# A change to a kernel

A Trainium2 kernel in Tile. Each change is traced through the code before it is run; then its result is given, and at the end why.

## The inputs

From the reference program:

~~~python
D_MODEL = 1024
BATCH = 1
SEQ = 256
DEPTH = 2
CTX_LEN = 256
GRID_W = 64
N_HEADS = 16
HEAD_DIM = D_MODEL // N_HEADS
D_FF = 2816
N_MIXERS = 2
NA_KH_MAX = 8
NA_KW = 16
NA_QC = 16
NA_KBW = 2 * NA_KW
CONV_W = 3
ROPE_BASE = 10000.0
N_MOD = 9
N_NA_LAYERS = (DEPTH + N_MIXERS - 1) // N_MIXERS
N_CONV_LAYERS = DEPTH // N_MIXERS
DN_ALPHA = (2.0 * DEPTH) ** 0.25
DN_BETA = (8.0 * DEPTH) ** -0.25
LN_EPS = 1e-6
kernel_name = "hybrid_natten_shortconv_deepnorm_dit"
_drawn_inputs = setup_inputs
def setup_inputs(seed: int = 0) -> dict:
    key = jax.random.key(seed)
    ks = jax.random.split(key, 16)
    D, F = D_MODEL, D_FF
    def nrm(k, shape, s):
        return jax.random.normal(k, shape, jnp.float32) * s
    return {
        "x": nrm(ks[0], (BATCH, SEQ, D), 1.0),
        "c": nrm(ks[1], (BATCH, D), 1.0),
        "ctx": nrm(ks[2], (BATCH, CTX_LEN, D), 1.0),
        "c_ctx": nrm(ks[3], (D,), 1.0),
        "ada_w": nrm(ks[4], (DEPTH, D, N_MOD * D), 0.5 * D ** -0.5),
        "ada_b": nrm(ks[5], (DEPTH, N_MOD * D), 0.02),
        "ln_g": 1.0 + nrm(ks[6], (DEPTH, 3, D), 0.02),
        "ln_b": nrm(ks[7], (DEPTH, 3, D), 0.02),
        "ffn_w_in": nrm(ks[8], (DEPTH, 2, D, 2 * F), D ** -0.5),
        "ffn_w_out": nrm(ks[9], (DEPTH, 2, F, D), DN_BETA * F ** -0.5),
        "na_w_qkv": nrm(ks[10], (N_NA_LAYERS, D, 3 * D), D ** -0.5),
        "na_w_out": nrm(ks[11], (N_NA_LAYERS, D, D), DN_BETA * D ** -0.5),
        "na_rpb": nrm(ks[12], (N_NA_LAYERS, N_HEADS, 2 * NA_KH_MAX - 1, 2 * NA_KW - 1), 0.1),
        "sc_w_in": nrm(ks[13], (N_CONV_LAYERS, D, 3 * D), D ** -0.5),
        "sc_conv": nrm(ks[14], (N_CONV_LAYERS, CONV_W, D), CONV_W ** -0.5),
        "sc_w_out": nrm(ks[15], (N_CONV_LAYERS, D, D), DN_BETA * D ** -0.5),
    }
def setup_inputs(seed=0):
    import zlib
    import numpy as np
    out = dict(_drawn_inputs(seed))
    spreads = {}
    factors = {'ctx': 200.0, 'ada_b': 4.438, 'na_rpb': 64.0, 'c_ctx': 8.0}
    for name, (base, spread) in spreads.items():
        noise = np.random.default_rng([zlib.crc32(name.encode()), seed]).standard_normal(out[name].shape)
        drawn = base * np.exp(spread * noise) if base else spread * noise
        out[name] = jnp.asarray(drawn.astype(out[name].dtype))
    for name, factor in factors.items():
        out[name] = (out[name] * factor).astype(out[name].dtype)
    return out
~~~

## The kernel

This version passes the check below.

~~~python
from contextlib import ExitStack
from itertools import islice
import concourse.bass as bass
import concourse.tile as tile
from concourse import mybir
from concourse.masks import make_identity
from concourse._compat import with_exitstack
F32 = mybir.dt.float32
F32R = mybir.dt.float32r
AF = mybir.ActivationFunctionType
ALU = mybir.AluOpType
AX = mybir.AxisListType
PSUM = bass.MemoryType.PSUM
P = 128
D = 1024
FF = 2816
KC = D // P
NH = 16
HD = 64
ALPHA = float((2.0 * 2) ** 0.25)
EPS = 1e-6
NP = FF // 256
UK = 2
KU = KC // UK
UN = UK * 512
NACT = 38
S2 = 7
WB = (4, 5, 5)
PB = {"mm": 3, "at": 3, "tp": 2}
W_EARLY = 60
ADA_LATE = 100
LN_EARLY = 60
LEAD = 6
XAT = 1
A_LAG = 2
A_PRE = 2
R0 = 2.4
R1 = 2.9
R2 = 2.1
R3 = 1.0
LN_LAG = 5
G_LAG = 3
@with_exitstack
def backbone_kernel(
    ctx: ExitStack,
    tc: tile.TileContext,
    x, c, ctxt, c_ctx, ada_w, ada_b, ln_g, ln_b,
    ffn_w_in, ffn_w_out, na_w_qkv, na_w_out, na_rpb_rev,
    sc_w_in, sc_conv, sc_w_out, rope_tab, win_mask, out,
):
    nc = tc.nc
    sync = nc.sync
    cp = ctx.enter_context(tc.tile_pool(name="cp", bufs=1))
    wp = ctx.enter_context(tc.tile_pool(name="wp", bufs=3))
    ap = ctx.enter_context(tc.tile_pool(name="ap", bufs=NACT))
    sp = ctx.enter_context(tc.tile_pool(name="sp", bufs=2))
    pp = ctx.enter_context(tc.tile_pool(name="pp", bufs=4, space=PSUM))
    ctx.enter_context(tc.manual_schedule(engines={mybir.EngineType.PE}))
    phase = tc.tile_pool(name="ph0", bufs=1)
    hp = phase.__enter__()
    uid = [0]
    w_early = [0]
    ext = [0, 0]
    ada_late = [0]
    def nm(s):
        uid[0] += 1
        return f"{s}_{uid[0]}"
    def act(dt=F32, s="a"):
        return ap.tile([P, 512], dt, tag="act", name=nm(s))
    def bank(tag, s):
        return pp.tile([P, 512], F32, tag=tag, bufs=PB[tag], name=nm(s))
    def mmb(s="mm", t=0):
        return bank("at" if t % 2 else "mm", s)
    def tpb(s="tp"):
        return bank("tp", s)
    def split(src, hi, lo):
        nc.scalar.activation(hi, src, AF.Copy)
        nc.vector.tensor_tensor(out=lo, in0=src, in1=hi.bitcast(F32), op=ALU.subtract)
    clock = [0]
    waiting = []
    background = [None, 0.0, 0.0]
    class Late:
        def __init__(self, n, fn):
            self.due, self.fn, self.val, self.done = clock[0] + n, fn, None, False
            waiting.append(self)
        def get(self):
            if not self.done:
                self.done = True
                waiting.remove(self)
                self.val = self.fn()
            return self.val
    def settle():
        while waiting:
            waiting[0].get()
    def bg_step():
        with tc.high_priority(offset=-ada_late[0]):
            if next(background[0], 0) == 0:
                background[0] = None
    def tick(n=1):
        clock[0] += n
        for w in [w for w in waiting if w.due <= clock[0]]:
            w.get()
        background[2] += background[1] * n
        while background[0] is not None and background[2] >= 1:
            background[2] -= 1
            bg_step()
    def set_background(gen, rate):
        background[:] = [gen, rate, 0.0]
    def drain():
        while background[0] is not None:
            bg_step()
    def mmu(ps, ops, first, last):
        n = len(ops)
        for i, (lh, ll, rh, rl) in enumerate(ops):
            nc.tensor.matmul(ps, lh, rh, start=first and i == 0, stop=False)
            nc.tensor.matmul(ps, lh, rl, start=False, stop=False)
        for i, (lh, ll, rh, rl) in enumerate(ops):
            nc.tensor.matmul(ps, ll, rh, start=False, stop=last and i == n - 1)
    def wunit(srcs, kn, s):
        raw = wp.tile([P, UN], F32, tag="wr", bufs=WB[0], name=nm(s + "r"))
        ext[1] += 1
        if ext[0] and ext[1] % 8 in (2, 5, 7):
            hi = hp.tile([P, UN], F32R, tag="whx", bufs=3, name=nm(s + "h"))
            lo = hp.tile([P, UN], F32R, tag="wlx", bufs=3, name=nm(s + "l"))
        else:
            hi = wp.tile([P, UN], F32R, tag="wh", bufs=WB[1], name=nm(s + "h"))
            lo = wp.tile([P, UN], F32R, tag="wl", bufs=WB[2], name=nm(s + "l"))
        rv, hv, lv = (t[:, :kn * 512].rearrange("p (a b) -> p a b", a=kn) for t in (raw, hi, lo))
        with tc.high_priority(offset=w_early[0]):
            for src, c in srcs:
                sync.dma_start(rv[:, :, c:c + src.shape[2]], src)
            split(raw[:, :kn * 512], hi[:, :kn * 512], lo[:, :kn * 512])
        return hv, lv
    def wrows(w, r0, n, c0, s):
        src = w[r0:r0 + n * P, c0:c0 + 512].rearrange("(k p) n -> p k n", p=P)
        return wunit([(src, 0)], n, s)
    def wpair(w, u, c0, c1, s):
        if c1 == c0 + 256:
            return wrows(w, u * UK * P, UK, c0, s)
        src = w[u * UK * P:(u + 1) * UK * P, :].rearrange("(k p) n -> p k n", p=P)
        return wunit([(src[:, :, c0:c0 + 256], 0), (src[:, :, c1:c1 + 256], 256)], UK, s)
    ident = cp.tile([P, P], F32, tag="ident", name="ident")
    make_identity(nc, ident)
    lnc = cp.tile([P, 2], F32, tag="lnc", name="lnc")
    nc.gpsimd.memset(lnc[:, 0:1], EPS)
    nc.gpsimd.memset(lnc[:, 1:2], -0.5)
    cst = cp.tile([P, KC, 32], F32, tag="cst", name="cst")
    nc.vector.memset(cst, 0.0)
    warm = cp.tile([1, 1], F32, tag="warm", name="warm")
    nc.gpsimd.memset(warm, 0.0)
    nc.scalar.activation(warm, warm, AF.Silu)
    crow = cp.tile([16, P], F32, tag="crow", name="crow")
    sync.dma_start(crow[0:8], c[0].rearrange("(a b) -> a b", b=P))
    sync.dma_start(crow[8:16], c_ctx.rearrange("(a b) -> a b", b=P))
    pt = tpb("ctp")
    nc.tensor.transpose(pt[:, 0:16], crow, ident[0:16, 0:16])
    nc.scalar.activation(cst[:, :, 0:2], pt[:, 0:16].rearrange("p (v k) -> p k v", v=2), AF.Silu)
    ones = cp.tile([P, 32], F32, tag="ones", name="ones")
    nc.vector.memset(ones, 1.0)
    sel = cp.tile([P, 4], F32, tag="sel", name="sel")
    idv = ident.rearrange("p (o m e) -> p o m e", o=2, m=2)
    nc.vector.tensor_tensor(out=sel.rearrange("p (m v) -> p m v", m=2), in0=idv[:, 0, :, 0:2],
                            in1=idv[:, 1, :, 0:2], op=ALU.add)
    win_sb = cp.tile([P, 64], F32, tag="wmask", name="wmask")
    rope = cp.tile([P, 2, 4, HD], F32, tag="rope", name="rope")
    scr = [tc.dram_tile([2, 9 * D], F32, name=f"scr{i}") for i in range(2)]
    xscr = tc.dram_tile([2 * P, D], F32, name="xscr")
    bscr = tc.dram_tile([NH, 64, 7, 64], F32, name="bscr")
    def ada(vecs):
        acc = {}
        for l, m in dict.fromkeys((l, m) for l, m, _ in vecs):
            for k in range(KC):
                w = hp.tile([P, D], F32, tag="ar", bufs=3, name=nm("ar"))
                sync.dma_start(w, ada_w[l, k * P:(k + 1) * P, m * D:(m + 1) * D])
                for i, vec in enumerate(vecs):
                    if vec[:2] != (l, m):
                        continue
                    if k == 0:
                        acc[i] = [hp.tile([P, 512], F32, tag="acc", bufs=4, name=nm("acc")) for _ in range(2)]
                    sc = cst[:, k, vec[2]:vec[2] + 1]
                    for h in range(2):
                        src, a = w[:, h * 512:(h + 1) * 512], acc[i][h]
                        if k == 0:
                            nc.vector.tensor_scalar(a, src, sc, None, op0=ALU.mult)
                        else:
                            nc.vector.scalar_tensor_tensor(out=a, in0=src, scalar=sc, in1=a,
                                                           op0=ALU.mult, op1=ALU.add)
                yield 1
        n = 2 * len(vecs)
        bt = hp.tile([P, 512], F32, tag="adab", name=nm("adab"))
        for i, (l, m, v) in enumerate(vecs):
            sync.dma_start(bt[64 * i:64 * i + 64],
                           bass.AP(ada_b.tensor, ada_b.offset + (l * 9 + m) * D, [[512, 2], [0, 32], [1, 512]]))
        yield 1
        yield 1
        yield 1
        rows = hp.tile([P, 512], F32, tag="adar", name=nm("adar"))
        ps = tpb("ada")
        for i in range(len(vecs)):
            for h in range(2):
                j = 2 * i + h
                nc.tensor.matmul(ps[32 * j:32 * j + 32, :], ones, acc[i][h], start=True, stop=True)
        nc.vector.tensor_tensor(out=rows[:32 * n], in0=ps[:32 * n], in1=bt[:32 * n], op=ALU.add)
        for i, (l, m, v) in enumerate(vecs):
            sync.dma_start(scr[l][v, m * D:(m + 1) * D].rearrange("(a b) -> a b", b=512),
                           rows[64 * i:64 * i + 64:32, :])
        yield 1
    def stream(*groups):
        for g in groups:
            yield from ada(g)
    def row_bc(src, half, s, pool=None):
        t = pool(s) if pool else act(F32, s)
        sync.dma_start(t, bass.AP(src.tensor, src.offset + half * 512, [[0, P], [1, 512]]))
        return t
    def mod_rows(l, m, s):
        return [row_bc(scr[l][0, m * D:(m + 1) * D], h, s) for h in range(2)]
    def ln_rows(l, i, pool=None):
        return ([row_bc(ln_g[l, i], h, "lng", pool) for h in range(2)],
                [row_bc(ln_b[l, i], h, "lnb", pool) for h in range(2)])
    def fold_cols(l, v, m, ln):
        r = sp.tile([32, P], F32, tag="mrow", bufs=2, name=nm("mrow"))
        for i, src in enumerate((scr[l][v, (m + 1) * D:(m + 2) * D], scr[l][v, m * D:(m + 1) * D],
                                 ln_g[ln[0], ln[1]], ln_b[ln[0], ln[1]])):
            sync.dma_start(r[8 * i:8 * i + 8], src.rearrange("(a b) -> a b", b=P))
        def rest():
            ps = tpb("mcT")
            nc.tensor.transpose(ps[:, 0:32], r, ident[0:32, 0:32])
            c = sp.tile([P, 6, KC], F32, tag="gcol", bufs=2, name=nm("gcol"))
            nc.vector.tensor_copy(c[:, 0:4].rearrange("p a b -> p (a b)"), ps[:, 0:32])
            nc.vector.scalar_tensor_tensor(out=c[:, 4], in0=c[:, 0], scalar=1.0, in1=c[:, 2], op0=ALU.add, op1=ALU.mult)
            nc.vector.scalar_tensor_tensor(out=c[:, 5], in0=c[:, 0], scalar=1.0, in1=c[:, 3], op0=ALU.add, op1=ALU.mult)
            nc.vector.tensor_tensor(out=c[:, 5], in0=c[:, 5], in1=c[:, 1], op=ALU.add)
            return c[:, 4], c[:, 5]
        return Late(6, rest)
    def residual(ps, xt, gate, wgt, alpha, stats=None):
        t = sp.tile([P, 512], F32, tag="tmp", bufs=3, name=nm("res"))
        nc.vector.scalar_tensor_tensor(out=t, in0=ps, scalar=wgt, in1=gate, op0=ALU.mult, op1=ALU.mult)
        if alpha is None:
            nc.vector.tensor_tensor(out=xt, in0=xt, in1=t, op=ALU.add)
        else:
            nc.vector.scalar_tensor_tensor(out=xt, in0=xt, scalar=alpha, in1=t, op0=ALU.mult, op1=ALU.add)
        if stats is not None:
            nc.vector.bn_stats(stats, xt)
    def stat_tile():
        return sp.tile([P, 2, 6], F32, tag="stats", bufs=6, name=nm("st"))
    def finish_stats(st):
        mv = sp.tile([P, 2], F32, tag="mv", bufs=6, name=nm("mv"))
        nc.vector.bn_aggr(mv, st)
        rs = sp.tile([P, 1], F32, tag="rs", bufs=6, name=nm("rs"))
        nc.gpsimd.tensor_tensor(out=rs, in0=mv[:, 1:2], in1=lnc[:, 0:1], op=ALU.add)
        nc.gpsimd.tensor_tensor(out=rs, in0=rs, in1=lnc[:, 1:2], op=ALU.pow)
        return mv, rs
    def modulated(z, mv, rs, GB, lag):
        for h in range(2):
            nc.vector.tensor_scalar(z[h], z[h], mv[:, 0:1], rs, op0=ALU.subtract, op1=ALU.mult)
        def rest():
            G, B = GB.get()
            res = []
            for h in range(2):
                ps = tpb("hT")
                for k in range(4):
                    nc.tensor.transpose(ps[:, k * P:(k + 1) * P], z[h][:, k * P:(k + 1) * P], ident)
                t = sp.tile([P, 512], F32, tag="s2", bufs=S2, name=nm("h"))
                with tc.high_priority(offset=LN_EARLY):
                    for k in range(4):
                        nc.scalar.activation(t[:, k * P:(k + 1) * P], ps[:, k * P:(k + 1) * P], AF.Identity,
                                             bias=B[:, 4 * h + k:4 * h + k + 1], scale=G[:, 4 * h + k:4 * h + k + 1])
                    hi, lo = act(F32R, "hTh"), act(F32R, "hTl")
                    split(t, hi, lo)
                res.append((hi, lo))
            return res
        return Late(lag, rest)
    def hsl(hT, k):
        hi, lo = hT.get()[k // 4]
        s = (k % 4) * P
        return hi[:, s:s + P], lo[:, s:s + P]
    def lead_in(np):
        r = range(KU)
        o = [(0, 0, u) for u in r] + [(0, 1, u) for u in r[:2]] + [(1, 0, u) for u in r] + [(1, 1, u) for u in r[:2]]
        o += [(t, 1, u) for u in r[2:] for t in range(2)]
        return o + [(t, p, u) for p in range(2, np) for u in r for t in range(2)]
    def panels(cols, w, hTs, order, done, s):
        units, banks = {}, {}
        for t, p, u in order:
            if (p, u) not in units:
                units[p, u] = wpair(w, u, *cols[p], s)
            if (t, p) not in banks:
                banks[t, p] = mmb(s, t)
            hi, lo = units[p, u]
            ops = [(*hsl(hTs[t], UK * u + i), hi[:, i], lo[:, i]) for i in range(UK)]
            mmu(banks[t, p], ops, u == 0, u == KU - 1)
            if u == KU - 1:
                done(p, t, banks.pop((t, p)))
            yield
            tick()
    def run(gen):
        for _ in gen:
            pass
    def gated(func, finish, s):
        part, res = {}, []
        def done(p, t, bk):
            g = sp.tile([P, 256], F32, tag="s2", bufs=S2, name=nm("sil"))
            nc.scalar.activation(g, bk[:, 0:256], func)
            nc.vector.tensor_tensor(out=g, in0=g, in1=bk[:, 256:512], op=ALU.mult)
            part[p, t] = g
            if t == 1:
                def rest():
                    ps = tpb(s)
                    for i in range(2):
                        g = part.pop((p, i))
                        for j in range(2):
                            nc.tensor.transpose(ps[:, j * 256 + i * P:j * 256 + (i + 1) * P], g[:, j * P:(j + 1) * P], ident)
                    return finish(p, ps)
                res.append(Late(G_LAG, rest))
        return done, res
    def order_skew(nu):
        u = [(n, i) for n in range(2) for i in range(nu)]
        o = []
        for i in range(len(u) + LEAD):
            if i < len(u):
                o.append((0, *u[i]))
            if i >= LEAD:
                o.append((1, *u[i - LEAD]))
        return o
    def order_late(nu):
        e = nu - 1
        banks = ((0, 0), (0, 1), (1, 0))
        o = [(t, n, u) for t, n in banks for u in range(e - 1)]
        o += [(t, n, u) for u in (e - 1, e) for t, n in banks]
        return o + [(1, 1, u) for u in range(nu)]
    def out_gemm(w, lhs, nk, order, evac, s, wrow0=0):
        nu = -(-nk // UK)
        units, banks = {}, {}
        for t, n, u in order:
            k0, kn = u * UK, min(UK, nk - u * UK)
            if (n, u) not in units:
                units[n, u] = wrows(w, wrow0 + k0 * P, kn, n * 512, s)
            if (t, n) not in banks:
                banks[t, n] = mmb(s, t)
            hi, lo = units[n, u]
            mmu(banks[t, n], [(*lhs(k0 + i, t), hi[:, i], lo[:, i]) for i in range(kn)], u == 0, u == nu - 1)
            if u == nu - 1:
                with tc.high_priority(offset=LN_EARLY):
                    evac(t, n, banks[t, n])
            yield
            tick()
    w_in, w_out = ffn_w_in[0, 0], ffn_w_out[0, 0]
    ab0 = [hp.tile([P, 512], F32, tag="acc", bufs=4, name=nm("ab0")) for _ in range(2)]
    for h in range(2):
        nc.vector.memset(ab0[h], 0.0)
        sync.dma_start(ab0[h][0:64], bass.AP(ada_b.tensor, ada_b.offset + h * 512, [[D, 2], [0, 32], [1, 512]]))
    xt = []
    for t in range(4):
        if t < 2:
            xt.append([act(F32, "x") for _ in range(2)])
        else:
            big = hp.tile([P, 2, 512], F32, tag="pt", bufs=4, name=nm("xc"))
            xt.append([big[:, 0], big[:, 1]])
    mcol = cp.tile([P, KC, 2, 2], F32, tag="mcol", name="mcol")
    hT0 = []
    def start_quarter(q):
        ps = tpb("ada")
        for k2 in range(KC // 2):
            w = hp.tile([P, D], F32, tag="ar", bufs=3, name=nm("ar")).rearrange("p (k m c) -> p k m c", k=2, m=2)
            for i in range(2):
                k = 2 * k2 + i
                sync.dma_start(w[:, i], bass.AP(ada_w.tensor, ada_w.offset + k * P * 9 * D + q * 256,
                                                [[9 * D, P], [D, 2], [1, 256]]))
            for j in range(4):
                i, m = j // 2, j % 2
                nc.tensor.matmul(ps[32 * j:32 * j + 32, 0:256], cst[:, 2 * k2 + i, :], w[:, i, m, :],
                                 start=(k2 == 0), stop=(k2 == KC // 2 - 1))
            if k2 % 2:
                yield
            if k2 == XAT:
                for t in range(4):
                    src = x[0] if t < 2 else ctxt[0]
                    sync.dma_start(xt[t][q // 2][:, (q % 2) * 256:(q % 2 + 1) * 256],
                                   src[(t % 2) * P:(t % 2 + 1) * P, q * 256:(q + 1) * 256])
        rows = sp.tile([P, 256], F32, tag="s2", bufs=S2, name=nm("rows"))
        nc.vector.tensor_tensor(out=rows, in0=ps[:, 0:256], in1=ab0[q // 2][:, (q % 2) * 256:(q % 2 + 1) * 256], op=ALU.add)
        def xT(k):
            px = tpb("xT")
            for t in range(4):
                nc.tensor.transpose(px[:, t * P:(t + 1) * P], xt[t][k // 4][:, (k % 4) * P:(k % 4 + 1) * P], ident)
            return px
        def mod(k, px):
            t = sp.tile([P, 512], F32, tag="s2", bufs=S2, name=nm("h"))
            for v in range(2):
                nc.vector.tensor_scalar(t[:, v * 256:(v + 1) * 256], px[:, v * 256:(v + 1) * 256],
                                        mcol[:, k, 1, v:v + 1], mcol[:, k, 0, v:v + 1], op0=ALU.mult, op1=ALU.add)
            hi, lo = act(F32R, "h0h"), act(F32R, "h0l")
            split(t, hi, lo)
            hT0.append((hi, lo))
        px = xT(2 * q)
        yield
        pc = tpb("mc")
        for i in range(2):
            nc.tensor.matmul(pc[:, 4 * i:4 * i + 4], rows[:, i * P:(i + 1) * P], sel, start=True, stop=True)
        pv = pc[:, 0:8].rearrange("p (k m v) -> p k m v", k=2, m=2)
        nc.vector.tensor_copy(mcol[:, 2 * q:2 * q + 2, 0, :], pv[:, :, 0, :])
        nc.vector.tensor_scalar(mcol[:, 2 * q:2 * q + 2, 1, :], pv[:, :, 1, :], 1.0, None, op0=ALU.add)
        mod(2 * q, px)
        yield
        mod(2 * q + 1, xT(2 * q + 1))
        yield
    def f0_mm(ps, units, j, z, ks):
        s = slice(z * 256 + j * P, z * 256 + (j + 1) * P)
        for k in ks:
            hi, lo = units[k // UK]
            lh, ll = hi[:, k % UK, s], lo[:, k % UK, s]
            nc.tensor.matmul(ps, lh, hT0[k][0], start=(k == 0), stop=False)
            nc.tensor.matmul(ps, lh, hT0[k][1], start=False, stop=False)
            nc.tensor.matmul(ps, ll, hT0[k][0], start=False, stop=(k == KC - 1))
    def f0_gate(bk):
        t = sp.tile([P, 512], F32, tag="s2", bufs=S2, name=nm("sil0"))
        nc.scalar.activation(t, bk[0], AF.Silu)
        nc.vector.tensor_tensor(out=t, in0=t, in1=bk[1], op=ALU.mult)
        hi, lo = act(F32R, "gh"), act(F32R, "gl")
        split(t, hi, lo)
        return hi, lo
    def w1(p, us=range(KU)):
        return [wpair(w_in, u, p * 256, FF + p * 256, "w1") for u in us]
    def bias_scratch():
        wm = win_sb.unsqueeze(1).to_broadcast([P, 7, 64])
        for h2 in range(NH // 2):
            raw = sp.tile([P, 7, 64], F32, tag="s2", bufs=S2, name=nm("braw"))
            for i in range(2):
                sync.dma_start(raw[64 * i:64 * i + 64],
                               bass.AP(na_rpb_rev.tensor, na_rpb_rev.offset + (2 * h2 + i) * 465 + 4 * 31 - 48,
                                       [[1, 64], [31, 7], [1, 64]]))
            bt = sp.tile([P, 7, 64], F32, tag="s2", bufs=S2, name=nm("bprep"))
            nc.vector.tensor_tensor(out=bt, in0=raw[:, :, ::-1], in1=wm, op=ALU.add)
            sync.dma_start(bscr[2 * h2:2 * h2 + 2].rearrange("h c a b -> (h c) a b"), bt)
    u0, u1 = [], []
    b0 = [[mmb("f0", z) for z in range(2)] for _ in range(2)]
    b1 = [mmb("f0", z) for z in range(2)]
    run(start_quarter(0))
    for q in range(4):
        nxt = start_quarter(q + 1) if q < 3 else iter(())
        u0 += w1(0, [q])
        u1 += w1(1, [q])
        ks = (2 * q, 2 * q + 1)
        for bk, un, j, z in [(b0[j][z], u0, j, z) for j in range(2) for z in range(2)] + [(b1[z], u1, 0, z) for z in range(2)]:
            f0_mm(bk, un, j, z, ks)
            next(nxt, 0)
        run(nxt)
    sync.dma_start(win_sb, win_mask)
    sync.dma_start(rope, rope_tab.rearrange("(t p) a b -> p t a b", p=P))
    w_early[0] = W_EARLY
    set_background(stream([(0, 2, 0), (0, 2, 1)], [(0, 3, 0), (0, 3, 1)], [(0, 4, 0), (0, 4, 1)],
                          [(0, 5, 0), (0, 6, 0)], [(0, 7, 0), (0, 8, 0)], [(1, 0, 0)]), 0.45)
    ada_late[0] = 0
    stats, gates, hTs = {}, [], {}
    GB = None
    parts = ((0, 4), (4, 8), (8, NP))
    for fh, (p0, p1) in enumerate(parts):
        gT = []
        for p in range(p0, p1):
            units = u0 if p == 0 else u1 if p == 1 else w1(p)
            for j in range(2):
                if p == 0:
                    bk = b0[j]
                elif p == 1 and j == 0:
                    bk = b1
                else:
                    bk = []
                    for z in range(2):
                        bk.append(mmb("f0", z))
                        for k in range(0, KC, 2):
                            f0_mm(bk[z], units, j, z, (k, k + 1))
                            tick()
                gT.append(f0_gate(bk))
        if fh == 0:
            bias_scratch()
            for v in range(2):
                big = hp.tile([P, 2, 512], F32, tag="pt", bufs=4, name=nm("gate"))
                sync.dma_start(big.rearrange("p a b -> p (a b)"),
                               bass.AP(scr[0].tensor, scr[0][v, 2 * D:3 * D].offset, [[0, P], [1, D]]))
                gates.append([big[:, 0], big[:, 1]])
            background[1] = 0.4
            ada_late[0] = ADA_LATE
        def evac(t, n, bank, fh=fh):
            if fh < 2:
                residual(bank, xt[t][n], gates[t // 2][n], 0.5, None if fh else ALPHA)
                return
            if n == 0:
                stats[t] = stat_tile()
            residual(bank, xt[t][n], gates[t // 2][n], 0.5, None, stats[t][:, n])
            if n == 1:
                mv, rs = finish_stats(stats[t])
                hTs[t] = modulated(xt[t], mv, rs, GB[t // 2], LN_LAG + (1 if t else 0))
        if fh == 2:
            drain()
            GB = [fold_cols(0, v, 3, (0, 0)) for v in range(2)]
        nk = 2 * (p1 - p0)
        order = [(t, n, u) for n in range(2) for t in range(4) for u in range(nk // UK)]
        run(out_gemm(w_out, lambda k, t: (gT[k][0][:, t * P:(t + 1) * P], gT[k][1][:, t * P:(t + 1) * P]),
                     nk, order, evac, "w2", wrow0=p0 * 256))
    def s2t(s):
        return sp.tile([P, 512], F32, tag="s2", bufs=S2, name=nm(s))
    def new_x(l, i, pool=None):
        lnr = ln_rows(l, i, pool)
        for t in range(2):
            for h in range(2):
                nc.vector.tensor_tensor(out=xt[t][h], in0=xt[t][h], in1=lnr[0][h], op=ALU.mult)
                nc.vector.tensor_tensor(out=xt[t][h], in0=xt[t][h], in1=lnr[1][h], op=ALU.add)
    def sub_end(w, lhs, nk, l, i, gm, wgt, nxt, s, order):
        gate = mod_rows(l, gm, "gate")
        lnr = None if nxt else ln_rows(l, i)
        GB = fold_cols(nxt[0], 0, nxt[1], (l, i)) if nxt else None
        st, hTs = {}, [None, None]
        def evac(t, n, bank):
            if n == 0:
                st[t] = stat_tile()
            residual(bank, xt[t][n], gate[n], wgt, ALPHA, st[t][:, n])
            if n == 1:
                mv, rs = finish_stats(st[t])
                if nxt:
                    hTs[t] = modulated(xt[t], mv, rs, GB, LN_LAG + t)
                else:
                    for h in range(2):
                        nc.vector.scalar_tensor_tensor(out=xt[t][h], in0=xt[t][h], scalar=mv[:, 0:1], in1=lnr[0][h],
                                                       op0=ALU.subtract, op1=ALU.mult)
                    for h in range(2):
                        nc.vector.scalar_tensor_tensor(out=xt[t][h], in0=xt[t][h], scalar=rs, in1=lnr[1][h],
                                                       op0=ALU.mult, op1=ALU.add)
                        sync.dma_start(out[0, t * P:(t + 1) * P, h * 512:(h + 1) * 512], xt[t][h])
        return out_gemm(w, lhs, nk, order, evac, s), hTs, (lambda: new_x(l, i))
    def lhs_T(tl):
        def f(k, t):
            s = (k % 2) * 256 + t * P
            g = tl[k // 2]
            hi, lo = g.get() if isinstance(g, Late) else g
            return hi[:, s:s + P], lo[:, s:s + P]
        return f
    def ffn(hTs, later, l, j, i, gm, nxt):
        def finish(p, ps):
            hi, lo = act(F32R, "gh"), act(F32R, "gl")
            split(ps, hi, lo)
            return hi, lo
        done, gT = gated(AF.Silu, finish, "gT")
        def done2(p, t, bk):
            done(p, t, bk)
            if p == 1 and t == 1:
                later()
        run(panels([(p * 256, FF + p * 256) for p in range(NP)], ffn_w_in[l, j], hTs, lead_in(NP), done2, "w1"))
        drain()
        g, hTs, later = sub_end(ffn_w_out[l, j], lhs_T(gT), 2 * NP, l, i, gm, 0.5, nxt, "w2", order_skew(NP))
        run(g)
        return hTs, later
    def rtile(n):
        if n == 256:
            return hp.tile([P, n], F32, tag="kr", bufs=8, name=nm("kr"))
        return sp.tile([P, n], F32, tag="s2", bufs=S2, name=nm("qr"))
    def roped(src, t, which, nh):
        n = nh * HD
        C = rope[:, t, 2 * which, :]
        S = rope[:, t, 2 * which + 1, :].rearrange("p (a b e) -> p a b e", a=2, b=2)
        r1 = rtile(n)
        r2 = sp.tile([P, n], F32, tag="tmp", bufs=3, name=nm("r2"))
        nc.vector.tensor_tensor(out=r1.rearrange("p (h d) -> p h d", h=nh), in0=src.rearrange("p (h d) -> p h d", h=nh),
                                in1=C.unsqueeze(1).to_broadcast([P, nh, HD]), op=ALU.mult)
        bv = src.rearrange("p (h a b e) -> p h a b e", h=nh, a=2, b=2)
        rv = r2.rearrange("p (h a b e) -> p h a b e", h=nh, a=2, b=2)
        for b in range(2):
            nc.vector.tensor_tensor(out=rv[:, :, :, b, :], in0=bv[:, :, :, 1 - b, :],
                                    in1=S[:, :, b, :].unsqueeze(1).to_broadcast([P, nh, 2, 16]), op=ALU.mult)
        nc.vector.tensor_tensor(out=r1, in0=r1, in1=r2, op=ALU.add)
        return r1
    def bias_tile(h, qt):
        bt = hp.tile([P, 256], F32, tag="bias", bufs=4, name=nm("bias"))
        for i in range(2):
            r = 2 * qt + i
            bias_dma[:] = [sync.dma_start(bt[64 * i:64 * i + 64], bscr[h, :, 3 - r:7 - r, :].rearrange("c a b -> c (a b)"))]
        return bt
    w_qkv = na_w_qkv[0]
    def tile_panel(c0, c1, hl, s, each):
        units = []
        for t, hT in enumerate(hl):
            bk = mmb(s)
            for u in range(KU):
                if t == 0:
                    units.append(wpair(w_qkv, u, c0, c1, s))
                hi, lo = units[u]
                mmu(bk, [(*hsl(hT, UK * u + i), hi[:, i], lo[:, i]) for i in range(UK)], u == 0, u == KU - 1)
                if u == KU - 1:
                    each(t, bk)
                yield
                tick()
    def kv_quarter(g, res):
        krs, v = [], []
        vt = [(act(F32R, "vh"), act(F32R, "vl")) for _ in range(2)]
        def each(t, bk):
            if t < 2:
                krs.append(roped(bk[:, 0:256], t, 1, 4))
            else:
                r1 = rtile(256)
                nc.scalar.activation(r1, bk[:, 0:256], AF.Copy)
                krs.append(r1)
            s = slice((t % 2) * 256, (t % 2) * 256 + 256)
            vh, vl = vt[t // 2]
            split(bk[:, 256:512], vh[:, s], vl[:, s])
            v.append((vh[:, s], vl[:, s]))
        yield from tile_panel(D + g * 256, 2 * D + g * 256, [hTs[t] for t in range(4)], "wkv", each)
        def rest():
            kT = []
            for j in range(2):
                ps = tpb("kT")
                for t in range(4):
                    nc.tensor.transpose(ps[:, t * P:(t + 1) * P], krs[t][:, j * P:(j + 1) * P], ident)
                hi, lo = act(F32R, "kTh"), act(F32R, "kTl")
                split(ps, hi, lo)
                kT.append((hi, lo))
            return kT
        res.append((Late(1, rest), v))
    def q_half(g, res):
        qrs = []
        yield from tile_panel(g * 512, g * 512 + 256, [hTs[0], hTs[1]], "wq", lambda t, bk: qrs.append(roped(bk, t, 0, 8)))
        def rest():
            qT = []
            for j in range(2):
                ps = tpb("qT")
                for i in range(2):
                    for t in range(2):
                        nc.tensor.transpose(ps[:, i * 256 + t * P:i * 256 + (t + 1) * P],
                                            qrs[t][:, (2 * j + i) * P:(2 * j + i + 1) * P], ident)
                hi, lo = act(F32R, "qTh"), act(F32R, "qTl")
                split(ps, hi, lo)
                qT.append((hi, lo))
            return qT
        res.append(Late(2, rest))
    oT = []
    bias_dma = []
    KV, Q = [], []
    def scores(h, qt):
        bt = bias_tile(h, qt)
        S = bank("at", "S")
        hq = h % 8
        p0 = 64 * (h % 2)
        ch = hq // 2
        qh, ql = Q[h // 8].get()[ch // 2]
        qs = slice((ch % 2) * 256 + qt * P, (ch % 2) * 256 + (qt + 1) * P)
        kh, kl = KV[h // 4][0].get()[(h % 4) // 2]
        ps = slice(p0, p0 + 64)
        mmu(S, [(qh[ps, qs], ql[ps, qs], kh[ps, :], kl[ps, :])], True, True)
        nc.vector.tensor_tensor(out=S[:, 0:256], in0=S[:, 0:256], in1=bt, op=ALU.add)
        mx = hp.tile([P, 3], F32, tag="mx", bufs=6, name=nm("mx"))
        nc.vector.tensor_reduce(out=mx[:, 0:1], in_=S, axis=AX.X, op=ALU.max, negate=True)
        pr = hp.tile([P, 512], F32, tag="pr", bufs=4, name=nm("pr"))
        nc.scalar.activation(pr, S, AF.Exp, bias=mx[:, 0:1], accum_out=mx[:, 1:2])
        nc.vector.reciprocal(mx[:, 2:3], mx[:, 1:2])
        nc.scalar.activation(pr, pr, AF.Copy, scale=mx[:, 2:3])
        return pr
    PT = {}
    def probs_T(h, qt, pr):
        if qt == 0:
            PT[h] = [hp.tile([P, 4, 256], F32R, tag="pt", bufs=4, name=nm("pT")) for _ in range(2)]
        pth, ptl = PT[h]
        pt = tpb("PT")
        for k in range(4):
            nc.tensor.transpose(pt[:, k * P:(k + 1) * P], pr[:, k * P:(k + 1) * P], ident)
        split(pt.rearrange("p (k q) -> p k q", k=4), pth[:, :, qt * P:(qt + 1) * P], ptl[:, :, qt * P:(qt + 1) * P])
    def values(h):
        pth, ptl = PT.pop(h)
        p0, hl = 64 * (h % 2), h % 4
        v = KV[h // 4][1]
        o = mmb("o")
        mmu(o[0:64, 0:256], [(*(z[:, hl * 64:(hl + 1) * 64] for z in v[k]), pth[:, k], ptl[:, k]) for k in range(4)], True, True)
        gch = h // 2
        if len(oT) <= gch // 2:
            oT.append([hp.tile([P, 512], F32R, tag="oT", bufs=6, name=nm("oT")) if len(oT) < 3 else act(F32R, "oT")
                       for _ in range(2)])
        oh, ol = oT[gch // 2]
        cs = slice((gch % 2) * 256, (gch % 2) * 256 + 256)
        nc.scalar.activation(oh[p0:p0 + 64, cs], o[0:64, 0:256], AF.Copy)
        nc.vector.tensor_tensor(out=ol[p0:p0 + 64, cs], in0=o[0:64, 0:256], in1=oh[p0:p0 + 64, cs].bitcast(F32),
                                op=ALU.subtract)
    phase.__exit__(None, None, None)
    phase = tc.tile_pool(name="ph1", bufs=1)
    hp = phase.__enter__()
    run(q_half(0, Q))
    run(kv_quarter(0, KV))
    def filler():
        yield from kv_quarter(1, KV)
        yield from kv_quarter(2, KV)
        yield from q_half(1, Q)
        yield from kv_quarter(3, KV)
    def last_filler():
        with tc.issue_after(bias_dma[-1].ins):
            for t in range(2):
                for h in range(2):
                    xt[t][h] = act(F32, "x")
                    sync.dma_start(xt[t][h], xscr[t * P:(t + 1) * P, h * 512:(h + 1) * 512])
            gen, nh, lt = sub_end(na_w_out[0], lhs_T(oT), KC, 0, 1, 5, 1.0, (0, 6), "wo", order_late(KU))
        box.extend([nh, lt])
        yield from gen
    box = []
    fill = filler()
    rate = [R0] * 6 + [R1] * 9 + [R2] * 7 + [9.9] * 2 + [R3] * 12
    credit = 0.0
    steps = [(h, qt) for h in range(NH) for qt in range(2)]
    prs = {}
    LAG = A_LAG
    fin = None
    def fill_some(n):
        for _ in range(n):
            if next(fill, 0) == 0:
                break
    new_x(0, 0, s2t)
    for t in range(2):
        for h in range(2):
            sync.dma_start(xscr[t * P:(t + 1) * P, h * 512:(h + 1) * 512], xt[t][h])
    fill_some(A_PRE)
    for i in range(len(steps) + LAG + 1):
        if i < len(steps):
            prs[i] = scores(*steps[i])
        credit += rate[min(i, len(rate) - 1)]
        n = int(credit)
        credit -= n
        if i >= 24 and fin is None:
            run(fill)
            fin = last_filler()
            fill = islice(fin, 9)
        fill_some((n + 1) // 2)
        if 0 <= i - LAG < len(steps):
            probs_T(*steps[i - LAG], prs.pop(i - LAG))
        fill_some(n // 2)
        j = i - LAG - 1
        if j >= 0 and steps[j][1] == 1:
            values(steps[j][0])
    run(fill)
    run(fin)
    phase.__exit__(None, None, None)
    hTs, later = box
    phase = tc.tile_pool(name="ph2", bufs=1)
    hp = phase.__enter__()
    ext[0] = 1
    set_background(stream([(1, 1, 0), (1, 2, 0)], [(1, 3, 0)]), 0.35)
    hTs, later = ffn(hTs, later, 0, 1, 2, 8, (1, 0))
    set_background(stream([(1, 4, 0), (1, 5, 0)], [(1, 6, 0)]), 0.35)
    hTs, later = ffn(hTs, later, 1, 0, 0, 2, (1, 3))
    set_background(stream([(1, 7, 0)]), 0.4)
    srow = cp.tile([24, P], F32, tag="srow", name="srow")
    sync.dma_start(srow, sc_conv[0].rearrange("j (k p) -> (j k) p", p=P))
    taps = cp.tile([P, 3, KC], F32, tag="taps", name="taps")
    def taps_rest():
        ps = tpb("scT")
        nc.tensor.transpose(ps[:, 0:24], srow, ident[0:24, 0:24])
        nc.vector.tensor_copy(taps.rearrange("p j k -> p (j k)"), ps[:, 0:24])
    taps_late = Late(8, taps_rest)
    w = sc_w_in[0]
    bT = [None] * 4
    bs = {}
    def conv(n, ps):
        taps_late.get()
        y = sp.tile([P, 512], F32, tag="s2", bufs=S2, name=nm("y"))
        for j in range(2):
            k = 2 * n + j
            u = ps[:, j * 256:(j + 1) * 256]
            yj = y[:, j * 256:(j + 1) * 256]
            nc.vector.tensor_scalar(yj, u, taps[:, 1, k:k + 1], None, op0=ALU.mult)
            nc.vector.scalar_tensor_tensor(out=yj[:, 1:256], in0=u[:, 0:255], scalar=taps[:, 0, k:k + 1],
                                           in1=yj[:, 1:256], op0=ALU.mult, op1=ALU.add)
            nc.vector.scalar_tensor_tensor(out=yj[:, 0:255], in0=u[:, 1:256], scalar=taps[:, 2, k:k + 1],
                                           in1=yj[:, 0:255], op0=ALU.mult, op1=ALU.add)
        nc.vector.tensor_tensor(out=y, in0=y, in1=bT[n].get(), op=ALU.mult)
        hi, lo = act(F32R, "yh"), act(F32R, "yl")
        split(y, hi, lo)
        return hi, lo
    cdone, yT = gated(AF.Copy, lambda p, ps: conv(p - 2, ps), "uT")
    def done(p, t, bk):
        if p >= 2:
            return cdone(p, t, bk)
        b = sp.tile([P, 512], F32, tag="s2", bufs=S2, name=nm("bs"))
        nc.scalar.activation(b, bk, AF.Copy)
        bs[p, t] = b
        if t == 1:
            for j in range(2):
                def rest(j=j):
                    ps = tpb("bT")
                    for i in range(2):
                        for t in range(2):
                            nc.tensor.transpose(ps[:, i * 256 + t * P:i * 256 + (t + 1) * P],
                                                bs[p, t][:, (2 * j + i) * P:(2 * j + i + 1) * P], ident)
                    b = act(F32, "bT")
                    nc.scalar.activation(b, ps, AF.Copy)
                    return b
                bT[2 * p + j] = Late(G_LAG, rest)
            if p == 1:
                later()
    cols = [(0, 256), (512, 768)] + [(D + n * 256, 2 * D + n * 256) for n in range(4)]
    run(panels(cols, w, hTs, lead_in(6), done, "wc"))
    drain()
    set_background(stream([(1, 8, 0)]), 0.35)
    g, hTs, later = sub_end(sc_w_out[0], lhs_T(yT), KC, 1, 1, 5, 1.0, (1, 6), "wo", order_late(KU))
    run(g)
    ffn(hTs, later, 1, 1, 2, 8, None)
    settle()
    phase.__exit__(None, None, None)
_INS = ["x", "c", "ctx", "c_ctx", "ada_w", "ada_b", "ln_g", "ln_b", "ffn_w_in", "ffn_w_out",
        "na_w_qkv", "na_w_out", "na_rpb", "sc_w_in", "sc_conv", "sc_w_out"]
def _shape_constants():
    import numpy as np
    t = np.arange(256)
    inv = 10000.0 ** (-np.arange(16) / 16)
    ar = (t // 64)[:, None] * inv[None]
    ac = (t % 64)[:, None] * inv[None]
    cos = np.stack([np.cos(ar), np.cos(ac)], 1).astype(np.float32)
    sin = np.stack([np.sin(ar), np.sin(ac)], 1).astype(np.float32)
    C = np.stack([cos, cos], 2).reshape(256, 64)
    S = np.stack([-sin, sin], 2).reshape(256, 64)
    q = np.float32(0.125)
    rope = np.stack([C * q, S * q, C, S], 1).astype(np.float32)
    qc = np.arange(64)
    w0 = np.clip(qc - 8, 0, 48)
    ok = (qc[None] >= w0[:, None]) & (qc[None] < w0[:, None] + 16)
    m = np.where(ok, 0.0, -1e30).astype(np.float32)
    return rope, np.concatenate([m, m], 0)
def kernel(**inputs):
    import numpy as np
    import concourse.bacc as bacc
    from concourse.bass_utils import run_bass_kernel_spmd
    nc = bacc.Bacc("TRN2", target_bir_lowering=False, num_devices=1)
    arrays, args = {}, []
    def add(name, a):
        a = np.ascontiguousarray(a)
        arrays[f"in_{name}_dram"] = a
        args.append(nc.dram_tensor(f"in_{name}_dram", a.shape, mybir.dt.from_np(a.dtype), kind="ExternalInput").ap())
    for name in _INS:
        a = np.asarray(inputs[name])
        if name == "na_rpb":
            a = a[0, :, :, ::-1]
        add(name, a)
    rope, mask = _shape_constants()
    add("rope", rope)
    add("mask", mask)
    args.append(nc.dram_tensor("out_0_dram", (1, 256, D), F32, kind="ExternalOutput").ap())
    with tile.TileContext(nc) as tc:
        backbone_kernel(tc, *args)
    r = run_bass_kernel_spmd(nc, [arrays], core_ids=[0])
    return r.results[0]["out_0_dram"]
~~~

## The check

Each version is built for the chip and then run in the instruction-level simulator with its race detector on. The run must end, and the outputs must be finite and agree with the reference within bounds. A version can fail by a data race, a semaphore race, a deadlock, NaN or inf, wrong values, a read of memory that it has not written, or a refusal by the build. The simulator fills memory that was never written with NaN and refuses most reads of bytes that still belong to an earlier tile. Tile gives a tile its slot at its first write; tiles of one tag take their slots in the order in which the code first writes them, while other ready work may be reordered; a deadlock over slots is found when the kernel is built. The race detector takes semaphore waits and drains, with what follows from them, as order. Queue order serves between TensorE's matmuls and transposes, except in the row-tile case below; on another engine it does not order a compute instruction's write after an earlier compute instruction's read, whatever the distance. It also counts as data races, when nothing orders them, two engines on one PSUM bank and 32-partition quadrant, reads included; two matmuls from different row tiles of one tiling mode into one bank and quadrant; and two Pool instructions in which different Q7 cores both read or both write the same 16 partitions, the cores being counted from each operand's start partition. A wait on an engine's compute instruction covers its earlier compute instructions. Most reads of SBUF or PSUM bytes last written under another tensor's name are refused, padding included.

## Change 1, to the kernel above

~~~diff
--- before.py
+++ after.py
@@ -34,6 +34,7 @@
 XAT = 1
 A_LAG = 2
 A_PRE = 2
+NX_AT = 2
 R0 = 2.4
 R1 = 2.9
 R2 = 2.1
@@ -60,7 +61,7 @@
     hp = phase.__enter__()
     uid = [0]
     w_early = [0]
-    ext = [0, 0]
+    ext = [1, 0]
     ada_late = [0]
     def nm(s):
         uid[0] += 1
@@ -119,9 +120,9 @@
     def wunit(srcs, kn, s):
         raw = wp.tile([P, UN], F32, tag="wr", bufs=WB[0], name=nm(s + "r"))
         ext[1] += 1
-        if ext[0] and ext[1] % 8 in (2, 5, 7):
-            hi = hp.tile([P, UN], F32R, tag="whx", bufs=3, name=nm(s + "h"))
-            lo = hp.tile([P, UN], F32R, tag="wlx", bufs=3, name=nm(s + "l"))
+        if ext[0] and ext[1] % (5 + ext[0]) in (2, 5, 7)[:ext[0]]:
+            hi = hp.tile([P, UN], F32R, tag="whx", bufs=ext[0], name=nm(s + "h"))
+            lo = hp.tile([P, UN], F32R, tag="wlx", bufs=ext[0], name=nm(s + "l"))
         else:
             hi = wp.tile([P, UN], F32R, tag="wh", bufs=WB[1], name=nm(s + "h"))
             lo = wp.tile([P, UN], F32R, tag="wl", bufs=WB[2], name=nm(s + "l"))
@@ -677,6 +678,7 @@
         nc.vector.tensor_tensor(out=ol[p0:p0 + 64, cs], in0=o[0:64, 0:256], in1=oh[p0:p0 + 64, cs].bitcast(F32),
                                 op=ALU.subtract)
     phase.__exit__(None, None, None)
+    ext[0] = 0
     phase = tc.tile_pool(name="ph1", bufs=1)
     hp = phase.__enter__()
     run(q_half(0, Q))
@@ -707,12 +709,13 @@
         for _ in range(n):
             if next(fill, 0) == 0:
                 break
-    new_x(0, 0, s2t)
-    for t in range(2):
-        for h in range(2):
-            sync.dma_start(xscr[t * P:(t + 1) * P, h * 512:(h + 1) * 512], xt[t][h])
     fill_some(A_PRE)
     for i in range(len(steps) + LAG + 1):
+        if i == NX_AT:
+            new_x(0, 0, s2t)
+            for t in range(2):
+                for h in range(2):
+                    sync.dma_start(xscr[t * P:(t + 1) * P, h * 512:(h + 1) * 512], xt[t][h])
         if i < len(steps):
             prs[i] = scores(*steps[i])
         credit += rate[min(i, len(rate) - 1)]
@@ -735,7 +738,7 @@
     hTs, later = box
     phase = tc.tile_pool(name="ph2", bufs=1)
     hp = phase.__enter__()
-    ext[0] = 1
+    ext[0] = 3
     set_background(stream([(1, 1, 0), (1, 2, 0)], [(1, 3, 0)]), 0.35)
     hTs, later = ffn(hTs, later, 0, 1, 2, 8, (1, 0))
     set_background(stream([(1, 4, 0), (1, 5, 0)], [(1, 6, 0)]), 0.35)
~~~

### Trace

1. Hunks in order.
- `NX_AT = 2`: new constant.
- `ext = [1, 0]`: the extra weight tags become active in pool `ph0`.
- `wunit`: modulus `5 + ext[0]`, residues `(2, 5, 7)[:ext[0]]`, tags `whx`/`wlx` with `bufs=ext[0]`, each tile `[P, 1024]` F32R, 4 KiB a partition.
- `ext[0] = 0` before `ph1`.
- `new_x(0, 0, s2t)` and the four `xscr` stores move into the loop at `i == 2`; they touch tags `s2` (7 slots), `tmp`, `act` (38 slots), `xt[0..1]` and DRAM `xscr`.
- `ext[0] = 3` after `ph2` is entered.

2. `ph1` and `ph2` rules. With `ext[0] = 0` the condition short-circuits and every unit uses `wh`/`wl`, as before. With 3 the modulus is 8, the residues are 2, 5, 7 and `bufs=3`, the old rule exactly. `ext[1] += 1` is unconditional and the number of `wunit` calls is unchanged, so the same units are chosen.

3. `ph0` rule: `ext[1] % 6 == 2`, one slot each for `whx` and `wlx`. Calls alternate u0, u1 per quarter: units 1 to 8, with u0 at 1, 3, 5, 7 and u1 at 2, 4, 6, 8. Units 2 (`u1[0]`) and 8 (`u1[3]`) go to the single `whx` slot. Can unit 8 be written while unit 2 still has readers?

4. Readers of `u1[0]`: the start loop reads it for `b1` (j = 0, k = 0, 1). Later, p = 1, j = 1 takes the `else` branch: `bk.append(mmb("f0", z))` and `f0_mm(bk[z], units, j, z, (k, k + 1))` over k = 0..7, reading `u1[0]` to `u1[3]`. In PE program order, the q = 3 matmuls into `b1[z]` read `u1[3]` (k = 6, 7) before the j = 1 matmuls read `u1[0]`. PE is under `manual_schedule`. The same cycle also exists through data, without PE order:
- z = 1 of j = 1 needs an `at` bank. All three are held by `b0[0][1]`, `b0[1][1]` and `b1[1]`, but `b0` frees without `u1`, so banks do not close a cycle.
- Within one bank, k runs 0, 1 (unit 2) first and 6, 7 (unit 8) last.
- z = 0 of j = 1 reads unit 2, then unit 8; z = 1 of j = 1 then reads unit 2 again.

The opening claim of a purely data cycle was too strong: z = 1 uses another bank and could in principle run its k = 0, 1 early. The cycle rests on PE order.

5. Check against the passing code, which had `wh` with 5 slots and 8 units in this loop. The u0 units die after their quarter, since `b0` covers both j. At q = 3, `u1[0..2]` are live, `u0[3]` and `u1[3]` arrive, which makes 5 and fits `WB[1] = 5` exactly. The count of 5 agrees with all four u1 units being live together until p = 1, j = 1. The orders in the kernel (`lead_in`, `order_skew`, `tick`) are written as PE issue order under `tc.manual_schedule(engines={mybir.EngineType.PE})`, whose body is not printed. The Trainium skill, "TensorE: Matmul & The Clock Gate", states that matmuls start and end in program order.

6. The new version on that order:
- `split` of unit 8 writes `whx` and needs the one slot, held by unit 2.
- Unit 2 is released after its last reader, the k = 1 matmul of p = 1, j = 1, z = 1.
- That matmul stands after the q = 3 `f0_mm(b1[0], u1, 0, 0, (6, 7))`, which reads `units[6 // 2]`, unit 8's `hi`.

So the write of unit 8 waits for the release of unit 2, the release waits for a matmul behind the q = 3 matmul, and that matmul waits for the write of unit 8. This is a closed cycle.

7. Does the residue count hold? `ext[1] += 1` precedes the test, so the first call has value 1. No `wunit` call comes before `u0 += w1(0, [q])`, because `start_quarter` loads through tag `ar`. `wpair(w_in, u, p*256, FF + p*256)` has `c1 != c0 + 256` and makes one `wunit` call. The values are q = 0: 1, 2; q = 1: 3, 4; q = 2: 5, 6; q = 3: 7, 8. Both 2 % 6 and 8 % 6 equal 2. Tags name the slots, and a free `wh` slot does not serve a `whx` tile, so the cycle stands.

8. Would free reordering of PE dissolve it? Both j = 1 banks would have to run k = 0, 1 before unit 8 is written. They need an `mm` and an `at` slot; `b0[0]` and `b0[1]` finish with u0 only and `f0_gate` frees them. That order is possible for an unconstrained scheduler. It is the opposite of the written order on the one engine put under a manual schedule. There are also `tick()` calls and background steps in between, whose `ar` loads sit on the `sync` queue and need no such unit. The escape therefore exists only if the manual schedule did not fix PE order.

9. Later `ph0` units. Unit 14 belongs to `w1(3)` (units 13 to 16) and follows unit 8, dead after p = 1. In `out_gemm` the order n, t, u keeps the `nu` units of one n live together: 4, 4 and 3 consecutive numbers, so at most one has residue 2. These close without a cycle.

10. Space. `ph0` held `ar` 12 KiB, `acc` 8, `adab` 2, `adar` 2 and `pt` 16, which is 40; the change adds 8, giving 48. `ph2` holds 24 plus 24 for `whx`/`wlx`, also 48, and it fits beside the same outer pools in the passing version. `srow` and `taps` are small. No refusal for space follows.

11. The moved `new_x`. `xt[0..1]` still hold the normalised values from `modulated`, whose transposes were consumed by `run(q_half(0, Q))`; Tile orders the overwrite after those reads. The four `s2t` rows are DMA-written and read at once by VectorE. The q tiles of `q_half(0)` were freed by `Q[0].get()`, and at i = 2 the filler is in `kv_quarter(1)`, whose `rtile(256)` uses tag `kr`. `s2` has room for four.

12. The `act` count with the later release. Live: `hTs` 16, `xt` 4, `qT` 4, KV0 8, KV1 `vt` 4, which is 36. Before i = 2 the filler has advanced 2 + 2 + 2 = 6 of 16 steps, so KV1's four `kT` tiles come near i = 6, after the stores free `xt`. That is within 38. `xscr` is written at i = 2 and read in `last_filler` at i ≥ 24, a dependency Tile tracks as it did for the earlier placement of the same tensor.

13. Weighing. Space, the `ph1`/`ph2` rules and the moved block close. The one fault is the single `whx`/`wlx` slot shared by `u1[0]` and `u1[3]`, which are live together under the written PE order. It arises in the start loop, and a deadlock over slots is found at build, so the version is expected to fail as a deadlock before any simulation.

Verdict before the run: it deadlocks (chance of passing: 6 in 100).

### Result

The version deadlocked.

~~~text
DeadlockException: Deadlock detected!
Tile w1h_98_539 (needed by I-543, InstActivation from kernel.py::78) is waiting for a slot of tag 'whx' of pool 'ph0' (bufs=1); all of that tag's slots are held by w1h_35_197.
Tile w1h_131_705 (needed by I-709, InstActivation from kernel.py::78) is waiting for a slot of tag 'wh' of pool 'wp' (bufs=5); all of that tag's slots are held by w1h_122_684, w1h_125_691, w1h_128_698, w1h_56_311, w1h_77_425.
Tile adab_219_1193 (needed by I-1194, InstDMACopy from kernel.py::193) is waiting for a slot of tag 'adab' of pool 'ph0' (bufs=1); all of that tag's slots are held by adab_145_830.
Tile w1r_155_872 (needed by I-875, InstDMACopy from kernel.py::132) is waiting for a slot of tag 'wr' of pool 'wp' (bufs=4); all of that tag's slots are held by w1r_130_704, w1r_149_858, w1r_152_865, w1r_97_538.
Tile acc_166_929 (needed by I-931, InstTensorScalarPtr from kernel.py::185) is waiting for a slot of tag 'acc' of pool 'ph0' (bufs=4); all of that tag's slots are held by acc_111_625, acc_112_626, acc_113_629, acc_114_630.
Tile ar_176_999 (needed by I-1000, InstDMACopy from kernel.py::175) is waiting for a slot of tag 'ar' of pool 'ph0' (bufs=3); all of that tag's slots are held by ar_165_927, ar_170_955, ar_175_981.
If the tiles on a line above must be live at the same time, raise bufs= for their tag or give some of them another tag.
  line 842, in kernel: with tile.TileContext(nc) as tc:
~~~

## Trying a fix

Step 6 found it: w1h_98_539 is unit 8, u1[3]; w1h_35_197 is unit 2, u1[0], holding the one whx slot. The wh, wr, adab, acc and ar lines are consequences. Putting residue 5 first supplies units with separate lifetimes, adding no slot.

~~~diff
--- before.py
+++ after.py
@@ -121,5 +121,5 @@
         raw = wp.tile([P, UN], F32, tag="wr", bufs=WB[0], name=nm(s + "r"))
         ext[1] += 1
-        if ext[0] and ext[1] % (5 + ext[0]) in (2, 5, 7)[:ext[0]]:
+        if ext[0] and ext[1] % (5 + ext[0]) in (5, 2, 7)[:ext[0]]:
             hi = hp.tile([P, UN], F32R, tag="whx", bufs=ext[0], name=nm(s + "h"))
             lo = hp.tile([P, UN], F32R, tag="wlx", bufs=ext[0], name=nm(s + "l"))
~~~

Units 5, 11, 17 and so on now share whx. Unit 5, u0[2], dies in quarter 2; unit 11 belongs to panel 2. Later members lie six apart, in different groups of four or three. Units 2, 4, 6, 7 and 8 need at most five wh slots. The ph2 set is unchanged and ph0 stays at 48 KiB. The remaining risk is a fault in the moved new_x block that the deadlock hid; its s2 and act counts appear to close. Chance of passing: 87 in 100.

The patched version passed the check.

The run confirms that sharing `whx` and `wlx` among units 5, 11, 17 and so on ends the deadlock, and that the moved `new_x` block and the space pass with it. The patched version was not run on a chip. The patch cures the fault: it adds no slot and keeps the one-in-six rule in `ph0`, changing only which units it picks. No single run isolates the moved block, and no other place needs mending.

## Why change 1 failed

The rule that decides the case is that a tile waits while all slots of its tag are held, and that the order written for PE is kept under `manual_schedule`. Two tiles that PE reads may share a single slot only if PE's last read of the first comes before its first read of the second in that order. The rule comes from the conditions of the check, the code and the message. In the kernel before the change, all eight units of the start loop used `wh` and `wl`, whose five slots covered `u1[0]` to `u1[3]` plus `u0[3]`.

On a chip. The build stops while the instructions are being ordered, so no program exists and nothing reaches a chip.

The trace in hindsight. Step 6 decided it, with the unit count of steps 3 and 7. Step 4's "The same cycle also exists through data, without PE order" is false: the cycle needs PE order, as that step itself then conceded. Step 12's count holds: the filler reaches 16 steps at the end of i = 5, and the `Late(1, rest)` that writes KV1's `kT` tiles is made and fires at i = 6. Step 1 is wrong to list `tmp` among the tags of the moved block: `new_x` and the stores use no `tmp` tile. Steps 5 and 8 rested on the unprinted `manual_schedule`; the deadlock settles that the reordering escape was not taken. The patched version keeps the moved `new_x` and the extra `ph0` tags, which agrees with steps 10 and 11.

To carry over. When a change routes some tiles to a tag with few slots, number the allocations by hand and list which chosen tiles are still read, in the fixed PE order, after the next chosen tile is first read. That count, plus the next tile itself, must not exceed the tag's `bufs`.
